# A change to a kernel

A Trainium2 kernel in Tile for eight cores. Each change is traced through the code before it is run; then its result is given, and at the end why.

## The inputs

From the reference program:

~~~python
D_MODEL = 2048
BATCH = 1
SEQ = 1024
DEPTH = 1
N_MIXERS = 2
EPS = 1e-6
CONV_WIDTH = 3
CONV_DIM = D_MODEL
GLA_HEADS = 4
GLA_KEY_DIM = D_MODEL // 2
GLA_VAL_DIM = D_MODEL
GLA_HEAD_K = GLA_KEY_DIM // GLA_HEADS
GLA_HEAD_V = GLA_VAL_DIM // GLA_HEADS
GLA_GATE_RANK = 16
GATE_LOGIT_NORMALIZER = 16.0
GLA_CHUNK = 64
GLA_IN_DIM = 2 * GLA_KEY_DIM + 2 * GLA_VAL_DIM + GLA_GATE_RANK
kernel_name = "hybrid_shortconv_gla_interleaved"
_drawn_inputs = setup_float32
def setup_float32(seed: int = 0) -> dict:
    key = jax.random.key(0)
    ks = jax.random.split(key, 16)
    nrm = lambda k, shape, s: jax.random.normal(k, shape, jnp.float32) * s
    return {
        "x": nrm(ks[0], (BATCH, SEQ, D_MODEL), 1.0),
        "norm0_w": 1.0 + nrm(ks[1], (D_MODEL,), 0.02),
        "conv0_w_in": nrm(ks[2], (D_MODEL, 4 * CONV_DIM), D_MODEL ** -0.5),
        "conv0_w_conv": nrm(ks[3], (CONV_DIM, CONV_WIDTH), CONV_WIDTH ** -0.5),
        "conv0_w_out": nrm(ks[4], (CONV_DIM, D_MODEL), CONV_DIM ** -0.5),
        "norm1_w": 1.0 + nrm(ks[5], (D_MODEL,), 0.02),
        "gla1_w_in": nrm(ks[6], (D_MODEL, GLA_IN_DIM), D_MODEL ** -0.5),
        "gla1_w_gk2": nrm(ks[7], (GLA_GATE_RANK, GLA_KEY_DIM), GLA_GATE_RANK ** -0.5),
        "gla1_b_gk2": nrm(ks[8], (GLA_KEY_DIM,), 0.01),
        "gla1_gn_w": 1.0 + nrm(ks[9], (GLA_HEAD_V,), 0.02),
        "gla1_w_out": nrm(ks[10], (GLA_VAL_DIM, D_MODEL), GLA_VAL_DIM ** -0.5),
        "norm_f_w": 1.0 + nrm(ks[11], (D_MODEL,), 0.02),
    }
def setup_float32(seed=0):
    import zlib
    import numpy as np
    out = dict(_drawn_inputs(seed))
    spreads = {}
    factors = {}
    for name, (base, spread) in spreads.items():
        noise = np.random.default_rng([zlib.crc32(name.encode()), seed]).standard_normal(out[name].shape)
        drawn = base * np.exp(spread * noise) if base else spread * noise
        out[name] = __import__('jax').numpy.asarray(drawn.astype(out[name].dtype))
    for name, factor in factors.items():
        out[name] = (out[name] * factor).astype(out[name].dtype)
    return out
def setup_inputs():
    return {k: jnp.asarray(v).astype(jnp.bfloat16) for k, v in setup_float32(0).items()}
~~~

## The kernel

This version passes the check below.

~~~python
import concourse.bass as bass
from concourse import mybir
from concourse.libnrt import (
    PhysicalAddress,
    get_dma_mask_from_physical,
    logical_to_physical_core_id,
)
F32 = mybir.dt.float32
BF16 = mybir.dt.bfloat16
ACT = mybir.ActivationFunctionType
ALU = mybir.AluOpType
AX = mybir.AxisListType
ENG = mybir.EngineType
R = 8
T = 1024
D = 2048
P = 128
KT = D // P
HT = 512
QT = 256
CW = D // R
NW = CW + 2
EPS = 1e-6
RG = [list(range(8))]
ORDER = (3, 1, 2, 0)
K_OUTER = 12
def input_shard_spec():
    eight = ("core_a", "core_b", "hbm")
    return {"conv0_w_out": (None, eight), "conv0_w_conv": (eight, None)}
def kernel(tc, ins, outs):
    nc = tc.nc
    with tc.manual_schedule(engines={ENG.PE, ENG.DVE, ENG.Activation, ENG.Pool, ENG.SP}):
        _body(tc, nc, ins, outs)
def _body(tc, nc, ins, outs):
    x = ins["x"][0]
    w_in = ins["conv0_w_in"]
    w_out = ins["conv0_w_out"]
    w_conv = ins["conv0_w_conv"]
    n0 = ins["norm0_w"]
    nf = ins["norm_f_w"]
    out = outs[0][0]
    pid_act = nc.scalar.partition_id()
    pid = nc.gpsimd.partition_id()
    with (
        tc.sbuf_pool(name="big", bufs=1) as big,
        tc.sbuf_pool(name="wk", bufs=2) as wk,
        tc.psum_pool(name="ps", bufs=8) as ps,
    ):
        n0_t = wk.tile([1, D], BF16, name="ob")
        n0_f = big.tile([P, KT], F32, name="n0_f")
        wc_t = big.tile([P, 2, 3], BF16, name="wc_t")
        wc_f = big.tile([P, 2, 3], F32, name="wc_f")
        nf_b = big.tile([P, CW], BF16, name="nf_b")
        xT = [big.tile([P, KT, HT], BF16, name=f"xT{h}") for h in range(2)]
        wt = big.tile([P, KT, 4, CW], BF16, name="wt")
        wo = big.tile([P, KT, CW], BF16, name="wo")
        x_own = big.tile([P, T // P, CW], BF16, name="x_own")
        ones = big.tile([P, P], F32, name="ones")
        warm = big.tile([P, HT], BF16, name="warm")
        one = big.tile([1, 1], BF16, name="one")
        eps_t = big.tile([P, 1], F32, name="eps_t")
        mhalf = big.tile([P, 1], F32, name="mhalf")
        PIECES = {"A": (0, HT, (0, 1)), "B1": (HT, QT, (0, 1)), "B2a": (HT + QT, QT, (0,)), "B2b": (HT + QT, QT, (1,))}
        y = {n: big.tile([P, len(c), t], BF16, name=f"y{n}") for n, (_, t, c) in PIECES.items()}
        ya = {n: big.tile([P, R, len(c), t], BF16, name=f"ya{n}") for n, (_, t, c) in PIECES.items()}
        NT = T // P
        snd = [big.tile([P, NW], BF16, name=f"snd{t}") for t in range(NT)]
        fin = [big.tile([P, R, NW], BF16, name=f"fin{t}") for t in range(NT)]
        cu = [big.tile([P, 2 + T], F32, name=f"cu{c}") for c in range(2)]
        r_b = big.tile([P, T], F32, name="r_b")
        r2_b = big.tile([P, T], F32, name="r2_b")
        def new():
            return ps.tile([P, HT], F32, name="mm")
        nc.vector.memset(warm[:], 0.0)
        nc.vector.memset(one[:], 1.0)
        nc.vector.memset(eps_t[:], EPS)
        nc.vector.memset(mhalf[:], -0.5)
        nc.vector.memset(ones[:], 1.0 / D)
        for c in range(2):
            nc.vector.memset(cu[c][:, 0:2], 0.0)
        w_g = w_in.rearrange("k (g c) -> k g c", g=4)
        def load_w(eng, p, j):
            eng.dma_start(
                out=wt[:, j, :, :], in_=w_g[j * P : (j + 1) * P, :, bass.ds(p * CW, CW)]
            )
        load_w(nc.scalar, pid_act, 0)
        nc.scalar.dma_start(out=n0_t[:], in_=n0[:].unsqueeze(0))
        load_w(nc.scalar, pid_act, 1)
        for k, n in [(0, 1), (1, 1)] + [(k, 2) for k in range(2, KT, 2)]:
            nc.sync.dma_start_transpose(
                out=xT[0][:, k : k + n, :], in_=x[0:HT, k * P : (k + n) * P]
            )
        for q in range(4):
            nc.sync.dma_start_transpose(
                out=xT[1][:, 4 * q : 4 * q + 4, :], in_=x[HT:T, q * 512 : (q + 1) * 512]
            )
        with nc.allow_non_contiguous_dma(reason="small"):
            nc.sync.dma_start(out=wc_t[:], in_=w_conv.rearrange("(c p) w -> p c w", p=P))
        for j in range(2, KT):
            load_w(nc.gpsimd, pid, j)
        nc.gpsimd.dma_start(out=wo[:], in_=w_out.rearrange("(k p) c -> p k c", p=P))
        nc.gpsimd.dma_start(
            out=x_own[:], in_=x[:, bass.ds(pid * CW, CW)].rearrange("(t p) c -> p t c", p=P)
        )
        nc.gpsimd.dma_start(
            out=nf_b[:], in_=nf[bass.ds(pid * CW, CW)].unsqueeze(0).to_broadcast([P, CW])
        )
        for f in fin:
            nc.gpsimd.memset(f[:].rearrange("p r c -> p (r c)").bitcast(F32), 0.0)
        pw = new()
        for _ in range(5):
            nc.tensor.matmul(pw[:], lhsT=warm[:, 0:P], rhs=warm[:], start=True, stop=True)
        pn = new()
        for k in range(KT):
            nc.tensor.matmul(
                pn[:, k : k + 1], lhsT=n0_t[:, k * P : (k + 1) * P], rhs=one[:], start=True, stop=True
            )
        nc.vector.tensor_copy(n0_f[:], pn[:, 0:KT])
        def scale_w(j):
            nc.vector.tensor_scalar(
                out=wt[:, j, :, :], in0=wt[:, j, :, :], scalar1=n0_f[:, j : j + 1],
                scalar2=None, op0=ALU.mult,
            )
        accs = {}
        def squares(h, ks, eng):
            for k in ks:
                if k == 0:
                    accs[h] = wk.tile([P, HT], F32, name="acc")
                    nc.scalar.activation(accs[h][:], xT[h][:, k, :], ACT.Square)
                else:
                    sq = wk.tile([P, HT], F32, name="sq")
                    nc.scalar.activation(sq[:], xT[h][:, k, :], ACT.Square)
                    eng.tensor_tensor(accs[h][:], accs[h][:], sq[:], op=ALU.add)
        def stats(h):
            st = new()
            nc.tensor.matmul(st[:], lhsT=ones[:], rhs=accs[h][:], start=True, stop=True)
            s = slice(h * HT, (h + 1) * HT)
            nc.vector.tensor_scalar(r2_b[:, s], st[:], EPS, None, op0=ALU.add)
            nc.vector.reciprocal(r2_b[:, s], r2_b[:, s])
            nc.scalar.activation(r_b[:, s], r2_b[:, s], ACT.Sqrt)
        def mm_in(pt, g, c, t0, tn, ks):
            h, o = t0 // HT, t0 % HT
            for k in ks:
                nc.tensor.matmul(
                    pt[:, 0:tn], lhsT=wt[:, k, g, c * P : (c + 1) * P], rhs=xT[h][:, k, o : o + tn],
                    start=(k == 0), stop=(k == KT - 1),
                )
        def mix(pt, c, t0, tn, dst):
            rs, r2s = r_b[:, t0 : t0 + tn], r2_b[:, t0 : t0 + tn]
            def tmp(n):
                return wk.tile([P, HT], F32, name=n)[:, 0:tn]
            zr, szr, cr, v0, v1 = (tmp(n) for n in ("zr", "szr", "cr", "v0", "v1"))
            o = 2 + t0
            nc.vector.tensor_tensor(zr, pt[3][:, 0:tn], rs, op=ALU.mult)
            nc.scalar.activation(zr, zr, ACT.Silu)
            nc.gpsimd.tensor_tensor(szr, zr, rs, op=ALU.mult)
            nc.vector.tensor_tensor(cr, pt[1][:, 0:tn], r2s, op=ALU.mult)
            nc.vector.tensor_tensor(cu[c][:, o : o + tn], pt[2][:, 0:tn], cr, op=ALU.mult)
            nc.scalar.activation(v0, cu[c][:, o - 2 : o - 2 + tn], ACT.Copy, scale=wc_f[:, c, 0:1])
            nc.vector.scalar_tensor_tensor(
                v1, cu[c][:, o - 1 : o - 1 + tn], wc_f[:, c, 1:2], v0, op0=ALU.mult, op1=ALU.add
            )
            nc.vector.scalar_tensor_tensor(
                v1, cu[c][:, o : o + tn], wc_f[:, c, 2:3], v1, op0=ALU.mult, op1=ALU.add
            )
            nc.vector.tensor_tensor(v1, v1, szr, op=ALU.mult)
            for d, lo, n in dst:
                nc.vector.tensor_tensor(d, pt[0][:, lo : lo + n], v1[:, lo : lo + n], op=ALU.mult)
        def group(c, t0, tn, dst):
            pt = {}
            for g in ORDER:
                pt[g] = new()
                mm_in(pt[g], g, c, t0, tn, range(KT))
            mix(pt, c, t0, tn, dst)
        def lhs_y(tt, k):
            r, c = k // 2, k % 2
            if tt < 4:
                return ya["A"][:, r, c, tt * P : (tt + 1) * P]
            if tt < 6:
                return ya["B1"][:, r, c, (tt - 4) * P : (tt - 3) * P]
            return ya["B2b" if c else "B2a"][:, r, 0, (tt - 6) * P : (tt - 5) * P]
        def mm_out(po, tt, ks, first, last):
            for i, k in enumerate(ks):
                nc.tensor.matmul(
                    po[:, 0:CW], lhsT=lhs_y(tt, k), rhs=wo[:, k, :],
                    start=(first and i == 0), stop=(last and i == len(ks) - 1),
                )
        def pre_norm(po, tt):
            s = snd[tt]
            rs = wk.tile([P, CW], F32, name="rs")
            nc.vector.tensor_tensor(rs[:], po[:, 0:CW], x_own[:, tt, :], op=ALU.add)
            junk = wk.tile([P, CW], F32, name="junk")
            ssq = wk.tile([P, 1], F32, name="ssq")
            nc.scalar.activation(junk[:], rs[:], ACT.Square, accum_out=ssq[:])
            nc.vector.tensor_tensor(s[:, 0:CW], rs[:], nf_b[:], op=ALU.mult)
            nc.vector.tensor_copy(s[:, CW : CW + 1], ssq[:])
            nc.vector.tensor_tensor(s[:, CW + 1 : NW], ssq[:], s[:, CW : CW + 1], op=ALU.subtract)
        def finish(tt, late):
            f = fin[tt]
            s1 = wk.tile([P, 1], F32, name="s1")
            nc.vector.tensor_reduce(s1[:], f[:, :, CW:NW], axis=AX.XY, op=ALU.add)
            s2 = wk.tile([P, 1], F32, name="s2")
            s3 = wk.tile([P, 1], F32, name="s3")
            if late:
                nc.scalar.activation(s2[:], s1[:], ACT.Sqrt, scale=1.0 / D, bias=eps_t[:])
                nc.vector.reciprocal(s3[:], s2[:])
            else:
                nc.vector.tensor_scalar(s2[:], s1[:], 1.0 / D, EPS, op0=ALU.mult, op1=ALU.add)
                nc.gpsimd.tensor_tensor(s3[:], s2[:], mhalf[:], op=ALU.pow)
            if tt >= 6:
                ob = wk.tile([P, R, CW], BF16, name="ob")
                o = ob[:]
            else:
                o = f[:, :, 0:CW]
            nc.vector.tensor_scalar(o, f[:, :, 0:CW], s3[:], None, op0=ALU.mult)
            nc.sync.dma_start(
                out=out[tt * P : (tt + 1) * P, :].rearrange("p (r c) -> p r c", r=R), in_=o
            )
        for k in range(KT):
            scale_w(k)
            squares(0, [k], nc.vector)
        nc.vector.tensor_copy(wc_f[:], wc_t[:])
        with tc.collective(
            replica_groups=RG,
            shared_outs=[t[:] for t in ya.values()] + [t[:] for t in fin],
            sems=len(PIECES) + NT,
        ) as cc:
            sem_y = dict(zip(PIECES, cc.sems))
            sem_f = cc.sems[len(PIECES) :]
            def gather_y(n):
                inc = cc.remote_dma_broadcast_einops(
                    ya[n][:], y[n][:], remote_sem=sem_y[n], repeat="R p c t -> S p R c t"
                )
                cc.wait_inc(sem_y[n], inc, acquire=[ya[n][:]])
            def gather_f(tts):
                for arm in tc.SwitchCoreId([ENG.Pool]):
                    me = arm.logical % R
                    phys = [
                        logical_to_physical_core_id(arm.logical - me + q, arm.node_id_4, trn_type="TRN2")
                        for q in range(R)
                    ]
                    masks = [get_dma_mask_from_physical(q, phys[0]) for q in phys]
                    pa = PhysicalAddress.from_phys(phys[0])
                    for tt in tts:
                        cc.remote_dma(
                            fin[tt][:, me, :], snd[tt][:], remote_sem=sem_f[tt],
                            pid=pa.pnc, routing_id=pa.rid, dma_engine_mask=masks[me],
                        )
                    if me == 0:
                        for tt in tts:
                            cc.wait_inc(
                                sem_f[tt], sum(m.bit_count() for m in masks), acquire=[fin[tt][:]]
                            )
            pt = {(g, c): new() for c in range(2) for g in ORDER if (g, c) != (0, 1)}
            for k in range(K_OUTER):
                for (g, c), t in pt.items():
                    mm_in(t, g, c, 0, HT, [k])
            stats(0)
            for (g, c), t in pt.items():
                mm_in(t, g, c, 0, HT, range(K_OUTER, KT))
            squares(1, range(0, 8), nc.gpsimd)
            mix({g: pt[g, 0] for g in range(4)}, 0, 0, HT, [(y["A"][:, 0, :], 0, HT)])
            squares(1, range(8, 16), nc.gpsimd)
            pt[0, 1] = new()
            mm_in(pt[0, 1], 0, 1, 0, HT, range(KT))
            mix({g: pt[g, 1] for g in range(4)}, 1, 0, HT, [(y["A"][:, 1, :], 0, HT)])
            gather_y("A")
            pt = {}
            for g in ORDER:
                pt[g] = new()
                mm_in(pt[g], g, 0, HT, HT, range(KT))
                if g == 1:
                    stats(1)
            mix(pt, 0, HT, HT, [(y["B1"][:, 0, :], 0, QT), (y["B2a"][:, 0, :], QT, QT)])
            gather_y("B2a")
            for tt in range(4):
                po = new()
                mm_out(po, tt, range(KT), True, True)
                pre_norm(po, tt)
            gather_f(range(4))
            group(1, HT, QT, [(y["B1"][:, 1, :], 0, QT)])
            gather_y("B1")
            for tt in range(4):
                finish(tt, False)
            group(1, HT + QT, QT, [(y["B2b"][:, 0, :], 0, QT)])
            gather_y("B2b")
            for tt in (4, 5):
                po = new()
                mm_out(po, tt, range(KT), True, True)
                pre_norm(po, tt)
                gather_f([tt])
            p6, p7 = new(), new()
            mm_out(p6, 6, range(0, KT, 2), True, False)
            mm_out(p7, 7, range(0, KT, 2), True, False)
            finish(4, True)
            mm_out(p6, 6, range(1, KT, 2), False, True)
            pre_norm(p6, 6)
            gather_f([6])
            finish(5, True)
            mm_out(p7, 7, range(1, KT, 2), False, True)
            pre_norm(p7, 7)
            gather_f([7])
            finish(6, True)
            finish(7, True)
~~~

## The check

Each version is built for the chip and then run in the instruction-level simulator with its race detector on. The run must end, and the outputs must be finite and agree with the reference within bounds. A version can fail by a data race, a semaphore race, a deadlock, NaN or inf, wrong values, a read of memory that it has not written, or a refusal by the build. The simulator fills memory that was never written with NaN and refuses most reads of bytes that still belong to an earlier tile. Tile gives a tile its slot at its first write; tiles of one tag take their slots in the order in which the code first writes them, while other ready work may be reordered; a deadlock over slots is found when the kernel is built. The race detector takes semaphore waits and drains, with what follows from them, as order. Queue order serves between TensorE's matmuls and transposes, except in the row-tile case below; on another engine it does not order a compute instruction's write after an earlier compute instruction's read, whatever the distance. It also counts as data races, when nothing orders them, two engines on one PSUM bank and 32-partition quadrant, reads included; two matmuls from different row tiles of one tiling mode into one bank and quadrant; and two Pool instructions in which different Q7 cores both read or both write the same 16 partitions, the cores being counted from each operand's start partition. A wait on an engine's compute instruction covers its earlier compute instructions. Most reads of SBUF or PSUM bytes last written under another tensor's name are refused, padding included.

## Change 1, to the kernel above

~~~diff
--- before.py
+++ after.py
@@ -1,5 +1,6 @@
 import concourse.bass as bass
 from concourse import mybir
+from concourse.masks import make_identity
 from concourse.libnrt import (
     PhysicalAddress,
     get_dma_mask_from_physical,
@@ -39,7 +40,6 @@
     n0 = ins["norm0_w"]
     nf = ins["norm_f_w"]
     out = outs[0][0]
-    pid_act = nc.scalar.partition_id()
     pid = nc.gpsimd.partition_id()
     with (
         tc.sbuf_pool(name="big", bufs=1) as big,
@@ -55,7 +55,8 @@
         wt = big.tile([P, KT, 4, CW], BF16, name="wt")
         wo = big.tile([P, KT, CW], BF16, name="wo")
         x_own = big.tile([P, T // P, CW], BF16, name="x_own")
-        ones = big.tile([P, P], F32, name="ones")
+        ones = big.tile([P, P], BF16, name="ones")
+        ident = big.tile([P, P], BF16, name="ident")
         warm = big.tile([P, HT], BF16, name="warm")
         one = big.tile([1, 1], BF16, name="one")
         eps_t = big.tile([P, 1], F32, name="eps_t")
@@ -83,8 +84,9 @@
             eng.dma_start(
                 out=wt[:, j, :, :], in_=w_g[j * P : (j + 1) * P, :, bass.ds(p * CW, CW)]
             )
+        nc.scalar.dma_start(out=n0_t[:], in_=n0[:].unsqueeze(0))
+        pid_act = nc.scalar.partition_id()
         load_w(nc.scalar, pid_act, 0)
-        nc.scalar.dma_start(out=n0_t[:], in_=n0[:].unsqueeze(0))
         load_w(nc.scalar, pid_act, 1)
         for k, n in [(0, 1), (1, 1)] + [(k, 2) for k in range(2, KT, 2)]:
             nc.sync.dma_start_transpose(
@@ -98,6 +100,9 @@
             nc.sync.dma_start(out=wc_t[:], in_=w_conv.rearrange("(c p) w -> p c w", p=P))
         for j in range(2, KT):
             load_w(nc.gpsimd, pid, j)
+        for f in fin:
+            nc.gpsimd.memset(f[:].rearrange("p r c -> p (r c)").bitcast(F32), 0.0)
+        make_identity(nc, ident[:])
         nc.gpsimd.dma_start(out=wo[:], in_=w_out.rearrange("(k p) c -> p k c", p=P))
         nc.gpsimd.dma_start(
             out=x_own[:], in_=x[:, bass.ds(pid * CW, CW)].rearrange("(t p) c -> p t c", p=P)
@@ -105,16 +110,17 @@
         nc.gpsimd.dma_start(
             out=nf_b[:], in_=nf[bass.ds(pid * CW, CW)].unsqueeze(0).to_broadcast([P, CW])
         )
-        for f in fin:
-            nc.gpsimd.memset(f[:].rearrange("p r c -> p (r c)").bitcast(F32), 0.0)
         pw = new()
-        for _ in range(5):
-            nc.tensor.matmul(pw[:], lhsT=warm[:, 0:P], rhs=warm[:], start=True, stop=True)
+        def warm_up(n):
+            for _ in range(n):
+                nc.tensor.matmul(pw[:], lhsT=warm[:, 0:P], rhs=warm[:], start=True, stop=True)
+        warm_up(6)
         pn = new()
         for k in range(KT):
             nc.tensor.matmul(
                 pn[:, k : k + 1], lhsT=n0_t[:, k * P : (k + 1) * P], rhs=one[:], start=True, stop=True
             )
+        warm_up(4)
         nc.vector.tensor_copy(n0_f[:], pn[:, 0:KT])
         def scale_w(j):
             nc.vector.tensor_scalar(
@@ -122,7 +128,7 @@
                 scalar2=None, op0=ALU.mult,
             )
         accs = {}
-        def squares(h, ks, eng):
+        def squares(h, ks):
             for k in ks:
                 if k == 0:
                     accs[h] = wk.tile([P, HT], F32, name="acc")
@@ -130,7 +136,10 @@
                 else:
                     sq = wk.tile([P, HT], F32, name="sq")
                     nc.scalar.activation(sq[:], xT[h][:, k, :], ACT.Square)
-                    eng.tensor_tensor(accs[h][:], accs[h][:], sq[:], op=ALU.add)
+                    acc = accs[h]
+                    if k == KT - 1:
+                        accs[h] = wk.tile([P, HT], BF16, name="accb")
+                    nc.vector.tensor_tensor(accs[h][:], acc[:], sq[:], op=ALU.add)
         def stats(h):
             st = new()
             nc.tensor.matmul(st[:], lhsT=ones[:], rhs=accs[h][:], start=True, stop=True)
@@ -145,33 +154,45 @@
                     pt[:, 0:tn], lhsT=wt[:, k, g, c * P : (c + 1) * P], rhs=xT[h][:, k, o : o + tn],
                     start=(k == 0), stop=(k == KT - 1),
                 )
-        def mix(pt, c, t0, tn, dst):
-            rs, r2s = r_b[:, t0 : t0 + tn], r2_b[:, t0 : t0 + tn]
-            def tmp(n):
-                return wk.tile([P, HT], F32, name=n)[:, 0:tn]
-            zr, szr, cr, v0, v1 = (tmp(n) for n in ("zr", "szr", "cr", "v0", "v1"))
-            o = 2 + t0
-            nc.vector.tensor_tensor(zr, pt[3][:, 0:tn], rs, op=ALU.mult)
-            nc.scalar.activation(zr, zr, ACT.Silu)
-            nc.gpsimd.tensor_tensor(szr, zr, rs, op=ALU.mult)
-            nc.vector.tensor_tensor(cr, pt[1][:, 0:tn], r2s, op=ALU.mult)
-            nc.vector.tensor_tensor(cu[c][:, o : o + tn], pt[2][:, 0:tn], cr, op=ALU.mult)
-            nc.scalar.activation(v0, cu[c][:, o - 2 : o - 2 + tn], ACT.Copy, scale=wc_f[:, c, 0:1])
-            nc.vector.scalar_tensor_tensor(
-                v1, cu[c][:, o - 1 : o - 1 + tn], wc_f[:, c, 1:2], v0, op0=ALU.mult, op1=ALU.add
-            )
-            nc.vector.scalar_tensor_tensor(
-                v1, cu[c][:, o : o + tn], wc_f[:, c, 2:3], v1, op0=ALU.mult, op1=ALU.add
-            )
-            nc.vector.tensor_tensor(v1, v1, szr, op=ALU.mult)
-            for d, lo, n in dst:
-                nc.vector.tensor_tensor(d, pt[0][:, lo : lo + n], v1[:, lo : lo + n], op=ALU.mult)
-        def group(c, t0, tn, dst):
-            pt = {}
-            for g in ORDER:
-                pt[g] = new()
-                mm_in(pt[g], g, c, t0, tn, range(KT))
-            mix(pt, c, t0, tn, dst)
+        class Mix:
+            def __init__(self, c, t0, tn, dst):
+                self.c, self.t0, self.tn, self.dst = c, t0, tn, dst
+                self.rs, self.r2s = r_b[:, t0 : t0 + tn], r2_b[:, t0 : t0 + tn]
+            def tmp(self, n):
+                return wk.tile([P, HT], F32, name=n)[:, 0 : self.tn]
+            def z(self, p):
+                zr, self.szr = self.tmp("zr"), self.tmp("szr")
+                nc.vector.tensor_tensor(zr, p[:, 0 : self.tn], self.rs, op=ALU.mult)
+                nc.scalar.activation(zr, zr, ACT.Silu)
+                nc.gpsimd.tensor_tensor(self.szr, zr, self.rs, op=ALU.mult)
+            def cc(self, p):
+                self.cr = self.tmp("cr")
+                nc.vector.tensor_tensor(self.cr, p[:, 0 : self.tn], self.r2s, op=ALU.mult)
+            def u(self, p):
+                v0, self.v1 = self.tmp("v0"), self.tmp("v1")
+                c, tn, o = self.c, self.tn, 2 + self.t0
+                v1 = self.v1
+                nc.vector.tensor_tensor(cu[c][:, o : o + tn], p[:, 0:tn], self.cr, op=ALU.mult)
+                nc.scalar.activation(v0, cu[c][:, o - 2 : o - 2 + tn], ACT.Copy, scale=wc_f[:, c, 0:1])
+                nc.vector.scalar_tensor_tensor(
+                    v1, cu[c][:, o - 1 : o - 1 + tn], wc_f[:, c, 1:2], v0, op0=ALU.mult, op1=ALU.add
+                )
+                nc.vector.scalar_tensor_tensor(
+                    v1, cu[c][:, o : o + tn], wc_f[:, c, 2:3], v1, op0=ALU.mult, op1=ALU.add
+                )
+                nc.vector.tensor_tensor(v1, v1, self.szr, op=ALU.mult)
+            def b(self, p):
+                for d, lo, n in self.dst:
+                    nc.vector.tensor_tensor(
+                        d, p[:, lo : lo + n], self.v1[:, lo : lo + n], op=ALU.mult
+                    )
+            def step(self, g, p):
+                (self.b, self.cc, self.u, self.z)[g](p)
+            def gates(self, gs):
+                for g in gs:
+                    p = new()
+                    mm_in(p, g, self.c, self.t0, self.tn, range(KT))
+                    self.step(g, p)
         def lhs_y(tt, k):
             r, c = k // 2, k % 2
             if tt < 4:
@@ -185,40 +206,37 @@
                     po[:, 0:CW], lhsT=lhs_y(tt, k), rhs=wo[:, k, :],
                     start=(first and i == 0), stop=(last and i == len(ks) - 1),
                 )
-        def pre_norm(po, tt):
+        def pre_norm(po, tt, added):
             s = snd[tt]
-            rs = wk.tile([P, CW], F32, name="rs")
-            nc.vector.tensor_tensor(rs[:], po[:, 0:CW], x_own[:, tt, :], op=ALU.add)
-            junk = wk.tile([P, CW], F32, name="junk")
-            ssq = wk.tile([P, 1], F32, name="ssq")
-            nc.scalar.activation(junk[:], rs[:], ACT.Square, accum_out=ssq[:])
-            nc.vector.tensor_tensor(s[:, 0:CW], rs[:], nf_b[:], op=ALU.mult)
-            nc.vector.tensor_copy(s[:, CW : CW + 1], ssq[:])
-            nc.vector.tensor_tensor(s[:, CW + 1 : NW], ssq[:], s[:, CW : CW + 1], op=ALU.subtract)
+            if added:
+                rs = po[:, 0:CW]
+            else:
+                rs = wk.tile([P, CW], F32, name="rs")[:]
+                nc.vector.tensor_tensor(rs, po[:, 0:CW], x_own[:, tt, :], op=ALU.add)
+            junk = wk.tile([P, CW], BF16, name="junk")
+            with nc.allow_low_precision(reason="one rounding of the finished partial sum"):
+                nc.scalar.activation(junk[:], rs, ACT.Square, accum_out=s[:, CW : CW + 1])
+            nc.vector.tensor_tensor(s[:, 0:CW], rs, nf_b[:], op=ALU.mult)
         def finish(tt, late):
             f = fin[tt]
-            s1 = wk.tile([P, 1], F32, name="s1")
-            nc.vector.tensor_reduce(s1[:], f[:, :, CW:NW], axis=AX.XY, op=ALU.add)
-            s2 = wk.tile([P, 1], F32, name="s2")
-            s3 = wk.tile([P, 1], F32, name="s3")
+            s1, s2, s3 = (wk.tile([P, 1], F32, name=n) for n in ("s1", "s2", "s3"))
+            nc.vector.tensor_reduce(s1[:], f[:, :, CW : CW + 1], axis=AX.XY, op=ALU.add)
             if late:
                 nc.scalar.activation(s2[:], s1[:], ACT.Sqrt, scale=1.0 / D, bias=eps_t[:])
                 nc.vector.reciprocal(s3[:], s2[:])
             else:
                 nc.vector.tensor_scalar(s2[:], s1[:], 1.0 / D, EPS, op0=ALU.mult, op1=ALU.add)
                 nc.gpsimd.tensor_tensor(s3[:], s2[:], mhalf[:], op=ALU.pow)
-            if tt >= 6:
-                ob = wk.tile([P, R, CW], BF16, name="ob")
-                o = ob[:]
-            else:
-                o = f[:, :, 0:CW]
-            nc.vector.tensor_scalar(o, f[:, :, 0:CW], s3[:], None, op0=ALU.mult)
-            nc.sync.dma_start(
-                out=out[tt * P : (tt + 1) * P, :].rearrange("p (r c) -> p r c", r=R), in_=o
-            )
+            ob = wk.tile([P, R, CW], BF16, name="ob")
+            o_v = out[tt * P : (tt + 1) * P, :].rearrange("p (r c) -> p r c", r=R)
+            n = 2 if tt >= 6 else 1
+            for i in range(n):
+                h = slice(i * R // n, (i + 1) * R // n)
+                nc.vector.tensor_scalar(ob[:, h, :], f[:, h, 0:CW], s3[:], None, op0=ALU.mult)
+                (nc.scalar if i else nc.sync).dma_start(out=o_v[:, h, :], in_=ob[:, h, :])
         for k in range(KT):
             scale_w(k)
-            squares(0, [k], nc.vector)
+            squares(0, [k])
         nc.vector.tensor_copy(wc_f[:], wc_t[:])
         with tc.collective(
             replica_groups=RG,
@@ -243,7 +261,7 @@
                     pa = PhysicalAddress.from_phys(phys[0])
                     for tt in tts:
                         cc.remote_dma(
-                            fin[tt][:, me, :], snd[tt][:], remote_sem=sem_f[tt],
+                            fin[tt][:, me, 0 : CW + 1], snd[tt][:, 0 : CW + 1], remote_sem=sem_f[tt],
                             pid=pa.pnc, routing_id=pa.rid, dma_engine_mask=masks[me],
                         )
                     if me == 0:
@@ -251,54 +269,72 @@
                             cc.wait_inc(
                                 sem_f[tt], sum(m.bit_count() for m in masks), acquire=[fin[tt][:]]
                             )
+            def out_tile(tt):
+                po = new()
+                mm_out(po, tt, range(KT), True, True)
+                pre_norm(po, tt, False)
             pt = {(g, c): new() for c in range(2) for g in ORDER if (g, c) != (0, 1)}
             for k in range(K_OUTER):
                 for (g, c), t in pt.items():
                     mm_in(t, g, c, 0, HT, [k])
+            squares(1, range(0, 4))
             stats(0)
             for (g, c), t in pt.items():
                 mm_in(t, g, c, 0, HT, range(K_OUTER, KT))
-            squares(1, range(0, 8), nc.gpsimd)
-            mix({g: pt[g, 0] for g in range(4)}, 0, 0, HT, [(y["A"][:, 0, :], 0, HT)])
-            squares(1, range(8, 16), nc.gpsimd)
-            pt[0, 1] = new()
-            mm_in(pt[0, 1], 0, 1, 0, HT, range(KT))
-            mix({g: pt[g, 1] for g in range(4)}, 1, 0, HT, [(y["A"][:, 1, :], 0, HT)])
+            squares(1, range(4, 8))
+            m = Mix(0, 0, HT, [(y["A"][:, 0, :], 0, HT)])
+            for g in ORDER:
+                m.step(g, pt[g, 0])
+            squares(1, range(8, 12))
+            m = Mix(1, 0, HT, [(y["A"][:, 1, :], 0, HT)])
+            for g in ORDER[:3]:
+                m.step(g, pt[g, 1])
+            m.gates([0])
             gather_y("A")
-            pt = {}
-            for g in ORDER:
-                pt[g] = new()
-                mm_in(pt[g], g, 0, HT, HT, range(KT))
-                if g == 1:
-                    stats(1)
-            mix(pt, 0, HT, HT, [(y["B1"][:, 0, :], 0, QT), (y["B2a"][:, 0, :], QT, QT)])
+            squares(1, range(12, 16))
+            m = Mix(0, HT, HT, [(y["B1"][:, 0, :], 0, QT), (y["B2a"][:, 0, :], QT, QT)])
+            p3 = new()
+            mm_in(p3, 3, 0, HT, HT, range(KT))
+            stats(1)
+            m.step(3, p3)
+            m.gates(ORDER[1:])
             gather_y("B2a")
-            for tt in range(4):
-                po = new()
-                mm_out(po, tt, range(KT), True, True)
-                pre_norm(po, tt)
-            gather_f(range(4))
-            group(1, HT, QT, [(y["B1"][:, 1, :], 0, QT)])
+            out_tile(0)
+            gather_f([0])
+            out_tile(1)
+            gather_f([1])
+            out_tile(2)
+            finish(0, False)
+            gather_f([2])
+            out_tile(3)
+            finish(1, False)
+            gather_f([3])
+            finish(2, False)
+            m = Mix(1, HT, QT, [(y["B1"][:, 1, :], 0, QT)])
+            m.gates(ORDER[:2])
+            finish(3, False)
+            m.gates(ORDER[2:])
             gather_y("B1")
-            for tt in range(4):
-                finish(tt, False)
-            group(1, HT + QT, QT, [(y["B2b"][:, 0, :], 0, QT)])
+            m = Mix(1, HT + QT, QT, [(y["B2b"][:, 0, :], 0, QT)])
+            m.gates(ORDER[:2])
+            out_tile(4)
+            gather_f([4])
+            out_tile(5)
+            gather_f([5])
+            m.gates(ORDER[2:3])
+            finish(4, True)
+            m.gates(ORDER[3:])
             gather_y("B2b")
-            for tt in (4, 5):
-                po = new()
-                mm_out(po, tt, range(KT), True, True)
-                pre_norm(po, tt)
-                gather_f([tt])
-            p6, p7 = new(), new()
-            mm_out(p6, 6, range(0, KT, 2), True, False)
-            mm_out(p7, 7, range(0, KT, 2), True, False)
-            finish(4, True)
-            mm_out(p6, 6, range(1, KT, 2), False, True)
-            pre_norm(p6, 6)
-            gather_f([6])
             finish(5, True)
-            mm_out(p7, 7, range(1, KT, 2), False, True)
-            pre_norm(p7, 7)
-            gather_f([7])
+            last = {tt: new() for tt in (6, 7)}
+            for tt, po in last.items():
+                nc.tensor.matmul(
+                    po[:, 0:CW], lhsT=ident[:], rhs=x_own[:, tt, :], start=True, stop=False
+                )
+                mm_out(po, tt, range(0, KT, 2), False, False)
+            for tt, po in last.items():
+                mm_out(po, tt, range(1, KT, 2), False, True)
+                pre_norm(po, tt, True)
+            gather_f([6, 7])
             finish(6, True)
             finish(7, True)
~~~

### Trace

1. The diff, in order.
 - Import of `make_identity`; `pid_act` moves behind the `n0_t` load.
 - `ones` F32 to BF16; new `ident` [128,128] BF16.
 - `fin` memsets and `make_identity` move ahead of the `wo`, `x_own`, `nf_b` loads on Pool.
 - Warm-up: 6 matmuls, `pn`, then 4 more into `pw`.
 - `squares`: all adds on DVE; last add goes into new tag `accb` (BF16).
 - `mix`/`group` become class `Mix` (`z`, `cc`, `u`, `b`), per-gate PSUM tiles.
 - `pre_norm`: sum of squares goes straight into BF16 `s[:, CW : CW + 1]`; `added` reads PSUM directly.
 - `finish`: one statistic column, `ob` for every tile, two DMAs for tiles 6 and 7.
 - `gather_f` sends 257 columns; the main sequence is re-interleaved; the residual of tiles 6 and 7 enters through `ident`.

2. Space, since the sum is near the limit (bytes per partition, rounded up to 32). Big pool: `n0_f`, `wc_t`, `wc_f`, `nf_b` 640; `xT` 32768; `wt` 32768; `wo` 8192; `x_own` 4096; `ones` and `ident` 512; `warm` 1024; three small tiles 96; `y` 4096; `ya` 32768; `snd` 8×544 = 4352; `fin` 8×4128 = 33024; `cu` 2×4128 = 8256; `r_b` and `r2_b` 8192. Sum 170784. Work pool, two slots each: `ob` 8192, `acc` 4096, `sq` 4096, `accb` 2048, five mix tags 20480, `rs` 2048, `junk` 1024, `s1`–`s3` 192. Sum 42176. Total 212960 against 208 KiB = 212992. It fits, with 32 bytes left under this rounding. The Trainium skill's SBUF page gives the usable size as approximately 208 KiB, so a small risk stays.

3. `n0_t` and the registers. `load_w` takes `p` as an argument, and `pid_act` is read on the Activation queue before `load_w(nc.scalar, pid_act, 0)`. `n0_t` still holds the first `ob` slot; its readers are the `pn` matmuls. The `ob` of tile 0 takes slot 2, tile 1 takes slot 1, and tile 2 waits for tile 0's output DMA. That DMA needs only DVE's earlier scale, so no cycle forms.

4. PSUM slots. `pw` is slot 1, `pn` slot 2, and the first six `pt` tiles take 3–8. The seventh needs the slot of `pw` or of `pn`; the last use of `pw`, `warm_up(4)`, precedes it on PE. `st` of `stats(0)` needs the other of the two; `pn` is freed by `tensor_copy(n0_f...)`, which precedes the scaling of the weights that the `pt` matmuls already consumed. Eight are then live: seven `pt` and `st`. `st` frees after one DVE add. The next tile, in `m.gates([0])`, comes after `st` and earlier `pt` tiles have readers queued, none of which needs that new tile. No slot cycle.

5. Statistics. For h=0, k=0 writes `acc`, k=1 to 14 add in place, and k=15 binds `accs[0]` to `accb` and writes `accb = acc + sq`. `stats(0)` reads that BF16 tile. For h=1 the calls cover 0–3, 4–7, 8–11, 12–15, all before `stats(1)`. Do the mixed dtypes harm? Now both operands of the matmul are BF16, and 1/2048 is a power of two. Each partition's sum is rounded once, about 0.2 to 0.4 percent, then 128 of them are averaged: small. Each `acc` tag has two slots for two halves.

6. `Mix`. `step` indexes `(b, cc, u, z)`, so g = 0, 1, 2, 3 give b, cc, u, z; ORDER runs z, cc, u, b. `szr` is written in z before u reads it; `cr` in cc before u; `v1` in u before b. The method named `cc` lives in class scope and does not shadow the collective `cc` in `_body`. For c=1, half 0, `ORDER[:3]` uses `pt[3,1]`, `pt[1,1]`, `pt[2,1]`, then gate 0 is computed fresh with start at k=0. `cu[1]` columns 2–513, 514–769, 770–1025 are written in that order; each conv read at o−2 finds written bytes, the first two being memset. `stats(1)` is issued before `m.step(3, p3)`, so `r_b[:, 512:]` has its writer first.

7. `pre_norm`. Is the BF16 accumulator output refused? It sits inside `allow_low_precision`. ACT writes column 256, DVE columns 0–255: disjoint bytes. Column 257 of `snd` is never written; does anyone read it? The send is `snd[tt][:, 0 : CW + 1]`, and `finish` reads `f[:, :, CW : CW + 1]` and `0:CW`. Column 257 of `fin` is only memset. One BF16 rounding per core of eight partial sums costs about 0.1 percent after the square root.

8. With `added`, ACT and DVE both read `po` in one bank. Could that be a bank race? The two are accesses to a single PSUM tensor, for which Tile serialises same-bank pairs of different engines; the Trainium skill's PSUM page makes such a collision an error only when they coincide. Ordered here.

9. Residual through PE. `ident.T @ x_own[:, tt, :]` is `x_own[:, tt, :]`, [128,256]. It starts each group; even k add with neither flag, odd k end with stop at k=15. Tiles 6 and 7 own separate banks, so the interleaved groups cannot clear each other's bits. `ident` is written on Pool by `make_identity` long before; its body is not printed, but its operand is an SBUF tile that Pool may write.

10. Collective order. Pool runs `gather_f([0])`, `gather_f([1])`, pow(0), `gather_f([2])`, pow(1), `gather_f([3])`, pow(2). pow(0) needs DVE's reduction of `fin[0]`, behind `pre_norm(2)`, which needs only `ya["A"]`. The B1 z product follows pow(2), then pow(3). For B2b, z's `szr` is queued ahead of `gather_f([4])`. On the core with `me == 0`, `finish(4, True)` blocks DVE until every core has sent tile 4, and each sends it after its own earlier `pre_norm(4)`. `b` of B2b follows `finish(4, True)`, and the same holds for tile 5 after it. Tiles 6 and 7 are both sent before waiting, each on its own semaphore. No core waits for a send that its peer has queued behind the same wait.

11. `finish`. `AX.XY` over [128,8,1] sums eight values. For n=2 the slices are 0–4 and 4–8, covering all of `ob`. Activation runs sqrt(6), DMA(6), sqrt(7), DMA(7), and DVE's order matches. `fin` is no longer overwritten, which removes a write. The `fin` memsets still precede the collective.

12. Weighing. Shapes, first writers, slots and cross-core waits close. The riskiest new access is the double read of `po` in the last two tiles, closed by the per-bank ordering within one tensor; beside it stands the 32-byte margin in SBUF. The forecast is that the version passes, with a refusal for space as the main alternative.

Verdict before the run: it passes the check (chance of passing: 77 in 100).

### Result

The version was refused by the build.

~~~text
ValueError: Not enough space for pool "wk" with 41.1875 kb per partition, max_allocated=0 in MemoryType.SB. There was 41.0625 kb per partition left
Pool allocated at kernel.py:55
~~~

## Trying a fix

The message gives pool "wk" 41.1875 kb, 42176 bytes, against 41.0625 kb left, 42048 bytes: 128 bytes short. The 42176 equals step 2's count. Step 2 counted 170784 bytes in "big", leaving 42208 of 212992; the build leaves 160 fewer, from something not printed. Before the change "wk" took 41216. The new tag "accb", two slots of 1024 bytes, adds 2048; "junk" in BF16 gives back 1024, and the dropped "ssq" 64: 960 more. The "accb" line sets it off. A repair must free at least 128 bytes. `junk` is never read, is BF16 and is first written after `stats(1)`, the last reader of "accb". Sharing that tag therefore saves 1024 bytes without changing a value or adding a slot cycle.

~~~diff
--- before.py
+++ after.py
@@ -214,5 +214,5 @@
                 rs = wk.tile([P, CW], F32, name="rs")[:]
                 nc.vector.tensor_tensor(rs, po[:, 0:CW], x_own[:, tt, :], op=ALU.add)
-            junk = wk.tile([P, CW], BF16, name="junk")
+            junk = wk.tile([P, CW], BF16, name="accb")
             with nc.allow_low_precision(reason="one rounding of the finished partial sum"):
                 nc.scalar.activation(junk[:], rs, ACT.Square, accum_out=s[:, CW : CW + 1])
~~~

"wk" falls to 41152 bytes against 42048 left, a margin of 896. The first two `junk` tiles take the slots of the two `accb` tiles, whose readers are the matmuls of `stats(0)` and `stats(1)`, both earlier on PE; no cycle forms. Nothing reads `junk`. The remaining risk is a fault the refusal hid, in the reordered PSUM use, `make_identity` or the two engines reading `po`. Chance of passing: 84 in 100.

The patched version passed the check.

The run confirms that moving `junk` to the tag "accb" lets both pools fit, and that no second fault hid behind the refusal; it was a simulator run, not one on a chip. The patch cures the fault and undoes no part of the change. It gives up separate slots: the first two `junk` writes wait for the matmuls of `stats(0)` and `stats(1)`, which come earlier in the code anyway. `rs` could share the tag "sq" instead; no run tested that.

## Why change 1 failed

The rule that decides the case is that a pool must fit in the bytes the pools before it left, each tag counting its largest tile once per slot; it comes from the message and from the way tags share slots. Nothing but spare room protected these lines before the change: `big` had the same size, as `ones` and `ident` in BF16 take the 512 bytes that `ones` took in F32, and with the same space left `wk` had 832 bytes spare.

On a chip. The build refuses this version, so no program exists and nothing reaches a chip.

The trace in hindsight. Step 2 went to the right place and its sums were right: its count for `wk` agrees with the message, and 170784 for `big` recounts correctly. The false part was the limit. "Total 212960 against 208 KiB = 212992. It fits" rested on a figure that the Trainium skill's SBUF page gives as approximate; the step itself noted this and kept only a small risk. With `big` at 170784 the two pools had 212832 bytes.

A margin of 32 bytes on an approximate limit was no ground for closing the step. The growth of `wk` was never computed against the kernel that passed; it would have shown how far the change had moved toward the edge. Step 12 then put the risk beside the double read of `po` and still forecast a pass. The patched version passed with that double read unchanged.

To carry over. When a change adds a tag, a slot or a larger tile to any pool in a nearly full SBUF, add up the bytes, each tag once per slot, and do not take a margin of a few dozen bytes under the approximate 208 KiB as a fit: here the build left 160 bytes fewer than that figure. Also count the growth over the version known to fit.
